# A change to a kernel

A Trainium2 kernel in Tile. Each change is traced through the code before it is run; then its result is given, and at the end why.

## The reference

~~~python
import math
import jax, jax.numpy as jnp
from jax import lax
import numpy as np
D_MODEL = 1024
BATCH = 1
SEQ = 2048
DEPTH = 1
MIX_WIDTH = D_MODEL
ATT_WIDTH = MIX_WIDTH // 2
POOL_WIDTH = MIX_WIDTH - ATT_WIDTH
HEAD_DIM = 64
N_Q_HEADS = ATT_WIDTH // HEAD_DIM
N_KV_HEADS = 2
Q_PER_KV = N_Q_HEADS // N_KV_HEADS
KV_WIDTH = N_KV_HEADS * HEAD_DIM
Q_BLOCK = 128
GRID_W = 64
AXIS_ROPE_DIM = HEAD_DIM // 2
ROPE_THETA = 10000.0
POOL_WINDOWS = (2, 4, 8, 16)
N_POOL_GROUPS = len(POOL_WINDOWS)
POOL_GROUP_DIM = POOL_WIDTH // N_POOL_GROUPS
IN_PROJ_WIDTH = ATT_WIDTH + 2 * KV_WIDTH + POOL_WIDTH
D_FF = 2816
CONV_W = 3
N_MOD = 6
EPS = 1e-6
kernel_name = "hybrid_gqa_pool_convffn_adaln_block"
def rmsnorm(x, g):
    xf = x.astype(jnp.float32)
    y = xf * lax.rsqrt(jnp.mean(xf * xf, axis=-1, keepdims=True) + EPS)
    return (y * g.astype(jnp.float32)).astype(x.dtype)
def axial_rope_tables(T):
    rows = T // GRID_W
    row = jnp.repeat(jnp.arange(rows), GRID_W).astype(jnp.float32)
    col = jnp.tile(jnp.arange(GRID_W), rows).astype(jnp.float32)
    inv = 1.0 / (ROPE_THETA ** (jnp.arange(0, AXIS_ROPE_DIM, 2, dtype=jnp.float32) / AXIS_ROPE_DIM))
    ang_r = row[:, None] * inv[None, :]
    ang_c = col[:, None] * inv[None, :]
    return jnp.cos(ang_r), jnp.sin(ang_r), jnp.cos(ang_c), jnp.sin(ang_c)
def rotate_chunk(u, cos, sin):
    half = AXIS_ROPE_DIM // 2
    u1, u2 = u[..., :half], u[..., half:]
    cos = cos[None, :, None, :]
    sin = sin[None, :, None, :]
    return jnp.concatenate([u1 * cos - u2 * sin, u2 * cos + u1 * sin], axis=-1)
def apply_axial_rope(u, tables):
    cr, sr, cc, sc = tables
    uf = u.astype(jnp.float32)
    out = jnp.concatenate([rotate_chunk(uf[..., :AXIS_ROPE_DIM], cr, sr),
                           rotate_chunk(uf[..., AXIS_ROPE_DIM:], cc, sc)], axis=-1)
    return out.astype(u.dtype)
def blocked_gqa(q, k, v):
    B, T = q.shape[0], q.shape[1]
    nb = T // Q_BLOCK
    q = q * jnp.asarray(1.0 / math.sqrt(HEAD_DIM), q.dtype)
    qb = q.reshape(B, nb, Q_BLOCK, N_KV_HEADS, Q_PER_KV, HEAD_DIM).transpose(1, 0, 2, 3, 4, 5)
    def one_block(qblk):
        s = jnp.einsum('bqkgd,bskd->bkgqs', qblk, k).astype(jnp.float32)
        p = jax.nn.softmax(s, axis=-1).astype(v.dtype)
        return jnp.einsum('bkgqs,bskd->bqkgd', p, v)
    o = lax.map(one_block, qb)
    return o.transpose(1, 0, 2, 3, 4, 5).reshape(B, T, N_Q_HEADS * HEAD_DIM)
def centred_mean_minus_self(u, w):
    B, T, C = u.shape
    uf = u.astype(jnp.float32)
    S = jnp.concatenate([jnp.zeros((B, 1, C), jnp.float32), jnp.cumsum(uf, axis=1)], axis=1)
    t = jnp.arange(T)
    lo = jnp.maximum(t - w // 2, 0)
    hi = jnp.minimum(t + w // 2 - 1, T - 1)
    win = S[:, hi + 1] - S[:, lo]
    cnt = (hi - lo + 1).astype(jnp.float32)[None, :, None]
    return (win / cnt - uf).astype(u.dtype)
def pool_mixer(u, w_pool, pool_scale):
    B, T, _ = u.shape
    ug = u.reshape(B, T, N_POOL_GROUPS, POOL_GROUP_DIM)
    pooled = jnp.stack([centred_mean_minus_self(ug[:, :, g], POOL_WINDOWS[g])
                        for g in range(N_POOL_GROUPS)], axis=2)
    mixed = jnp.einsum('btgc,gcd->btgd', pooled, w_pool)
    return mixed.reshape(B, T, POOL_WIDTH) * pool_scale
def conv_gated_ffn(h, w_up, conv_w, conv_b, w_down):
    u = h @ w_up
    up = jnp.pad(u, ((0, 0), (1, 1), (0, 0)))
    u = up[:, :-2] * conv_w[0] + up[:, 1:-1] * conv_w[1] + up[:, 2:] * conv_w[2] + conv_b
    gate, val = u[..., :D_FF], u[..., D_FF:]
    return (jax.nn.silu(gate) * val) @ w_down
def setup_inputs(seed: int = 0) -> dict:
    key = jax.random.key(seed)
    ks = jax.random.split(key, 16)
    f32 = jnp.float32
    nrm = lambda k, shape, s: jax.random.normal(k, shape, f32) * s
    return {
        "x": nrm(ks[0], (BATCH, SEQ, D_MODEL), 1.0),
        "c": nrm(ks[1], (BATCH, D_MODEL), 1.0),
        "w_ada": nrm(ks[2], (DEPTH, D_MODEL, N_MOD * D_MODEL), 0.5 * D_MODEL ** -0.5),
        "b_ada": nrm(ks[3], (DEPTH, N_MOD * D_MODEL), 0.01),
        "norm1_g": 1.0 + nrm(ks[4], (DEPTH, D_MODEL), 0.02),
        "w_in": nrm(ks[5], (DEPTH, D_MODEL, IN_PROJ_WIDTH), D_MODEL ** -0.5),
        "q_norm_g": 1.0 + nrm(ks[6], (DEPTH, HEAD_DIM), 0.02),
        "k_norm_g": 1.0 + nrm(ks[7], (DEPTH, HEAD_DIM), 0.02),
        "w_pool": nrm(ks[8], (DEPTH, N_POOL_GROUPS, POOL_GROUP_DIM, POOL_GROUP_DIM), POOL_GROUP_DIM ** -0.5),
        "pool_scale": 1.0 + nrm(ks[9], (DEPTH, POOL_WIDTH), 0.1),
        "w_out": nrm(ks[10], (DEPTH, MIX_WIDTH, D_MODEL), MIX_WIDTH ** -0.5),
        "norm2_g": 1.0 + nrm(ks[11], (DEPTH, D_MODEL), 0.02),
        "w_up": nrm(ks[12], (DEPTH, D_MODEL, 2 * D_FF), D_MODEL ** -0.5),
        "conv_w": nrm(ks[13], (DEPTH, CONV_W, 2 * D_FF), CONV_W ** -0.5),
        "conv_b": nrm(ks[14], (DEPTH, 2 * D_FF), 0.01),
        "w_down": nrm(ks[15], (DEPTH, D_FF, D_MODEL), D_FF ** -0.5),
    }
def reference(x, c, w_ada, b_ada, norm1_g, w_in, q_norm_g, k_norm_g, w_pool, pool_scale,
              w_out, norm2_g, w_up, conv_w, conv_b, w_down):
    B, T, D = x.shape
    tables = axial_rope_tables(T)
    c_act = jax.nn.silu(c)
    for l in range(DEPTH):
        mod = c_act @ w_ada[l] + b_ada[l]
        sh1, sc1, g1, sh2, sc2, g2 = [m[:, None, :] for m in jnp.split(mod, N_MOD, axis=-1)]
        h = rmsnorm(x, norm1_g[l]) * (1.0 + sc1) + sh1
        proj = h @ w_in[l]
        o0 = ATT_WIDTH
        o1 = o0 + KV_WIDTH
        o2 = o1 + KV_WIDTH
        q = proj[..., :o0].reshape(B, T, N_Q_HEADS, HEAD_DIM)
        k = proj[..., o0:o1].reshape(B, T, N_KV_HEADS, HEAD_DIM)
        v = proj[..., o1:o2].reshape(B, T, N_KV_HEADS, HEAD_DIM)
        u_pool = proj[..., o2:]
        q = apply_axial_rope(rmsnorm(q, q_norm_g[l]), tables)
        k = apply_axial_rope(rmsnorm(k, k_norm_g[l]), tables)
        att = blocked_gqa(q, k, v)
        pool = pool_mixer(u_pool, w_pool[l], pool_scale[l])
        mix = jnp.concatenate([att, pool], axis=-1) @ w_out[l]
        x = x + g1 * mix
        h2 = rmsnorm(x, norm2_g[l]) * (1.0 + sc2) + sh2
        x = x + g2 * conv_gated_ffn(h2, w_up[l], conv_w[l], conv_b[l], w_down[l])
    return x
_drawn_inputs = setup_inputs
def setup_inputs(seed=0):
    import zlib
    import numpy as np
    out = dict(_drawn_inputs(seed))
    spreads = {}
    factors = {'b_ada': 5.252,
     'norm1_g': 8.0,
     'q_norm_g': 8.0,
     'k_norm_g': 8.0,
     'pool_scale': 2.97,
     'norm2_g': 8.0,
     'conv_b': 34.441}
    for name, (base, spread) in spreads.items():
        noise = np.random.default_rng([zlib.crc32(name.encode()), seed]).standard_normal(out[name].shape)
        drawn = base * np.exp(spread * noise) if base else spread * noise
        out[name] = __import__('jax').numpy.asarray(drawn.astype(out[name].dtype))
    for name, factor in factors.items():
        out[name] = (out[name] * factor).astype(out[name].dtype)
    return out
~~~

## The kernel

This version passes the check below. Parts that the changes do not touch are left out, as marked.

~~~python
from contextlib import ExitStack
import numpy as np
import concourse.bass as bass
import concourse.tile as tile
from concourse import mybir
from concourse.masks import make_identity
from concourse._compat import with_exitstack
F32 = mybir.dt.float32
F32R = mybir.dt.float32r
AF = mybir.ActivationFunctionType
ALU = mybir.AluOpType
AX = mybir.AxisListType
PSUM = bass.MemoryType.PSUM
P = 128
T = 2048
D = 1024
KD = D // P
NH = 8
HD = 64
NKV = 2
NG = 4
D_FF = 2816
NF = D_FF // P
EPS = 1e-6
BT = 256
NB = T // BT
QC = 512
NC = T // QC
NKT = T // P
HT = 1024
SL = 342
def step(gen, n=1):
    for _ in range(n):
        try:
            next(gen)
        except StopIteration:
            return False
    return True
def drain(gen):
    for _ in gen:
        pass
@with_exitstack
def hybrid_block(ctx: ExitStack, tc: tile.TileContext, x, c, w_ada, b_ada, norm1_g, w_in,
# ... lines 44 to 46 left out
    V, S, G, PE, SP = nc.vector, nc.scalar, nc.gpsimd, nc.tensor, nc.sync
# ... lines 48 to 53 left out
    def rows(v):
        return v.rearrange("(a p) -> a p", p=P)
# ... lines 56 to 64 left out
    const = ctx.enter_context(tc.tile_pool(name="const", bufs=1))
    ident = const.tile([P, P], F32, name="ident")
    make_identity(nc, ident)
    identr = const.tile([P, P], F32R, name="identr")
    V.tensor_copy(out=identr, in_=ident)
    ones = const.tile([P, P], F32, name="ones")
    G.memset(ones, 1.0)
    onesz = const.tile([P, 192], F32, name="onesz")
    G.memset(onesz, 0.0)
    G.memset(onesz[:, 64:128], 1.0)
    onesr = const.tile([P, 192], F32R, name="onesr")
    V.tensor_copy(out=onesr, in_=onesz)
    mhalf = const.tile([P, 16], F32, name="mhalf")
    G.memset(mhalf, -0.5)
    cols = const.tile([P, 256], F32, name="cols")
    mod_c = const.tile([P, 4, KD], F32, name="mod_c")
    CC, CB, CN1, CN2, CPS, CCB, CW = 0, 8, 56, 64, 72, 76, 128
    def wcol(tap, j):
        n = tap * 44 + j
        return cols[:, CW + n:CW + n + 1] if n < 128 else cols[:, 120 + n - 128:121 + n - 128]
    def rstd_of(pool, ss, n, inv):
        r = pool.tile([P, n], F32, tag=f"rstd{n}", name="rstd", bufs=2)
        G.tensor_scalar(out=r, in0=ss, scalar1=inv, scalar2=EPS, op0=ALU.mult, op1=ALU.add)
        G.tensor_tensor(out=r, in0=r, in1=mhalf[:, 0:n], op=ALU.pow)
        return r
    with tc.tile_pool(name="p1", bufs=1) as p1, \
            tc.tile_pool(name="ps1", bufs=1, space=PSUM) as ps1:
        rows_a = p1.tile([P, P], F32, tag="rows", name="rows_a", bufs=2)
# ... lines 93 to 101 left out
        rows_b = p1.tile([P, P], F32, tag="rows", name="rows_b", bufs=2)
        SP.dma_start(out=rows_b, in_=cw[0:128])
        tp = ps1.tile([P, 512], F32, tag="tp", name="tpc", bufs=2)
        PE.transpose(out=tp[:, 0:128], in_=rows_a, identity=ident)
        PE.transpose(out=tp[:, 128:256], in_=rows_b, identity=ident)
        V.tensor_copy(out=cols, in_=tp[:, 0:256])
        cact = const.tile([P, KD], F32, name="cact")
        S.activation(out=cact, in_=cols[:, CC:CC + 8], func=AF.Silu)
        g10 = p1.tile([P, 10, HD], F32, name="g10")
        qkrow = p1.tile([1, 128], F32, name="qkrow")
        SP.dma_start(out=qkrow[:, 0:64], in_=q_norm_g.unsqueeze(0))
        SP.dma_start(out=qkrow[:, 64:128], in_=k_norm_g.unsqueeze(0))
        gq = ps1.tile([P, 512], F32, tag="tp", name="gq", bufs=2)
# ... lines 115 to 117 left out
        def big(tag):
            t = p1.tile([P, KD, BT], F32R, tag=tag, name=f"big_{tag}", bufs=2).bitcast(F32)
            t = t.rearrange("p k t -> p (k t)")
            return [t[:, 0:D], t[:, D:2 * D]]
        def small(tag, shape, dtype=F32R, bufs=1):
            t = p1.tile(shape, dtype, tag=tag, name=f"small_{tag}", bufs=bufs)
            if dtype is F32R:
                t = t.bitcast(F32)
            if len(shape) == 3:
                t = t.rearrange("p a b -> p (a b)")
            elif len(shape) == 4:
                t = t.rearrange("p a b c -> p (a b c)")
            return t[:, 0:D]
        def gen_acc(sec, acc, stage, ahead=2):
            was = []
            def load(k):
                if k < KD:
                    was.append(stage())
                    SP.dma_start(out=was[k], in_=w_ada[k * P:(k + 1) * P, sec * D:(sec + 1) * D])
# ... lines 137 to 148 left out
        def mod_col(sec, slot, acc):
            ps = ps1.tile([P, 512], F32, tag="pu", name=f"mc{sec}", bufs=2)
            for j in range(KD):
                PE.matmul(ps[:, j:j + 1], acc[:, j * P:(j + 1) * P], ones[:, 0:1], start=True, stop=True)
            V.tensor_tensor(out=mod_c[:, slot], in0=ps[:, 0:KD],
                            in1=cols[:, CB + 8 * sec:CB + 8 * sec + 8], op=ALU.add)
        def mod_scale(slot, cn):
            V.scalar_tensor_tensor(out=mod_c[:, slot], in0=mod_c[:, slot], scalar=1.0,
                                   in1=cols[:, cn:cn + 8], op0=ALU.add, op1=ALU.mult)
        def new_acc(sec):
            return p1.tile([P, D], F32, tag="macc", name=f"macc{sec}", bufs=1)
        def stage():
            return p1.tile([P, D], F32, tag="stage", name="stage", bufs=2)
        def gen_col(sec, slot, cn=None):
            acc = new_acc(sec)
            yield from gen_acc(sec, acc, stage)
            for _ in range(4):
                yield
            mod_col(sec, slot, acc)
            if cn is not None:
                mod_scale(slot, cn)
            yield
        def gen_row(sec, slot):
            acc = new_acc(sec)
            yield from gen_acc(sec, acc, stage)
            brow = stage()
            SP.dma_start(out=brow[0:1], in_=b_ada[sec * D:(sec + 1) * D].unsqueeze(0))
            for _ in range(4):
                yield
            for n in range(2):
                ps = ps1.tile([P, 512], F32, tag="pu", name=f"mr{sec}_{n}", bufs=2)
                PE.matmul(ps, ones, acc[:, n * 512:(n + 1) * 512], start=True, stop=False)
                PE.matmul(ps, ones[0:1, :], brow[0:1, n * 512:(n + 1) * 512], start=False, stop=True)
                V.tensor_copy(out=acc[:, n * 512:(n + 1) * 512], in_=ps)
                yield
            if slot == 1:
                SP.dma_start(out=g_scr, in_=acc)
                return
            wss = {}
            ks = (4, 5, 6, 7, 0, 1, 2, 3)
            for i, k in enumerate(ks):
                for k_ in ks[i:i + 2]:
                    if k_ not in wss:
                        wss[k_] = stage()
                        SP.dma_start(out=wss[k_], in_=w_out[k_ * P:(k_ + 1) * P])
                yield
                ws = wss[k]
                V.tensor_tensor(out=ws, in0=ws, in1=acc, op=ALU.mult)
                wh = p1.tile([P, D], F32R, tag="woh", name=f"woh{k}", bufs=1)
                S.copy(out=wh, in_=ws)
                V.tensor_tensor(out=ws, in0=ws, in1=wh.bitcast(F32), op=ALU.subtract)
                SP.dma_start(out=wo_scr[0, k * P:(k + 1) * P], in_=wh.bitcast(F32))
                SP.dma_start(out=wo_scr[1, k * P:(k + 1) * P], in_=ws)
                yield
        hts = {}
        def gen_h(b):
            xns = []
            for t in range(2):
                tok = b * BT + t * P
                xt = p1.tile([P, D], F32, tag="xt", name=f"xt{tok}", bufs=2)
                SP.dma_start(out=xt, in_=x[tok:tok + P])
                xn = p1.tile([P, D], F32, tag="xn", name=f"xn{tok}", bufs=2)
                ss = p1.tile([P, 1], F32, tag="ss", name=f"ss{tok}", bufs=2)
                S.activation(out=xn, in_=xt, func=AF.Square, accum_out=ss)
                r = rstd_of(p1, ss, 1, 1.0 / D)
                V.tensor_scalar(out=xn, in0=xt, scalar1=r, scalar2=None, op0=ALU.mult)
                xns.append(xn)
            yield
            h_hi = p1.tile([P, KD, BT], F32R, tag="h_hi", name=f"h_hi{b}", bufs=2)
            h_lo = p1.tile([P, KD, BT], F32R, tag="h_lo", name=f"h_lo{b}", bufs=2)
            hts[b] = (h_hi, h_lo)
            for kp in range(KD // 2):
                tp = ps1.tile([P, 2, BT], F32, tag="tp", name=f"tp{b}_{kp}", bufs=2)
                hf = p1.tile([P, 2, BT], F32, tag="hf", name=f"hf{b}_{kp}", bufs=2)
                for i in range(2):
                    k = 2 * kp + i
                    for t in range(2):
                        PE.transpose(out=tp[:, i, t * P:(t + 1) * P], in_=xns[t][:, k * P:(k + 1) * P],
                                     identity=ident)
                        yield
                for i in range(2):
                    k = 2 * kp + i
                    S.activation(out=hf[:, i], in_=tp[:, i], func=AF.Identity,
                                 scale=mod_c[:, 0, k:k + 1], bias=mod_c[:, 1, k:k + 1])
                V.tensor_copy(out=h_hi[:, 2 * kp:2 * kp + 2], in_=hf)
                V.tensor_tensor(out=h_lo[:, 2 * kp:2 * kp + 2], in0=hf,
                                in1=h_hi[:, 2 * kp:2 * kp + 2].bitcast(F32), op=ALU.subtract)
        h0 = gen_h(0)
        bufs_a = [stage(), stage()] + big("h_hi") + big("h_lo") + big("h_hi") + big("h_lo")
        acc_sc = small("woh", [P, D])
        acc_sh = new_acc(0)
        it = [0]
        def stage_a():
            it[0] += 1
            return bufs_a[(it[0] - 1) % len(bufs_a)]
        drain(gen_acc(1, acc_sc, stage_a, 8))
        step(h0)
        mod_col(1, 0, acc_sc)
        mod_scale(0, CN1)
        drain(gen_acc(0, acc_sh, stage_a, 8))
        mod_col(0, 1, acc_sh)
        wi_hi = p1.tile([P, KD, 1280], F32R, name="wi_hi")
        wi_lo = p1.tile([P, KD, 1280], F32R, name="wi_lo")
        bufs_w = [stage(), stage(), small("qst", [P, NH, P], F32), small("qhl", [P, NH, 2, HD]),
                  small("mst0", [P, NG, 264]), small("mst1", [P, NG, 264])]
        for n, c0 in enumerate((768, 896, 1024, 1152, 0, 128, 256, 384, 512, 640)):
            ws = bufs_w[n % len(bufs_w)].rearrange("p (k f) -> p k f", k=KD)
            cs = slice(c0, c0 + P)
            SP.dma_start(out=ws, in_=w_in[:, cs].rearrange("(k p) f -> p k f", p=P))
            S.copy(out=wi_hi[:, :, cs], in_=ws)
            V.tensor_tensor(out=wi_lo[:, :, cs], in0=ws, in1=wi_hi[:, :, cs].bitcast(F32), op=ALU.subtract)
            if n == 1:
                drain(h0)
        wp_hi = p1.tile([P, NG, P], F32R, name="wp_hi")
        wp_lo = p1.tile([P, NG, P], F32R, name="wp_lo")
        wps = stage()[:, 0:NG * P].rearrange("p (g d) -> p g d", g=NG)
        SP.dma_start(out=wps, in_=w_pool.rearrange("g c d -> c g d"))
        S.copy(out=wp_hi, in_=wps)
        V.tensor_tensor(out=wp_lo, in0=wps, in1=wp_hi.bitcast(F32), op=ALU.subtract)
        edge = p1.tile([P, NG, 16], F32, name="edge")
        for g in range(NG):
# ... lines 270 to 276 left out
        UW = BT + 24
        prev_u = [None] * NG
        def gen_u(b, us):
            h_hi, h_lo = hts[b]
            last = b == NB - 1
            for g in range(NG):
                u = p1.tile([P, UW], F32, tag=f"u{g}", name=f"u{b}_{g}", bufs=2)
                if b == 0:
                    G.memset(u[:, 0:16], 0.0)
                else:
                    G.tensor_copy(out=u[:, 0:16], in_=prev_u[g][:, BT:BT + 16])
                if last:
                    G.memset(u[:, BT + 16:BT + 24], 0.0)
                ps = ps1.tile([P, 512], F32, tag="pu", name=f"pu{b}_{g}", bufs=2)
                n = 0
                cs = slice(768 + g * P, 768 + (g + 1) * P)
                for k in range(KD):
                    for w_, h_ in ((wi_hi, h_hi), (wi_hi, h_lo), (wi_lo, h_hi)):
                        PE.matmul(ps[:, 0:BT], w_[:, k, cs], h_[:, k], start=n == 0, stop=n == 23)
                        n += 1
                        yield
                S.copy(out=u[:, 16:16 + BT], in_=ps[:, 0:BT])
                prev_u[g] = u
                us.append(u)
        def gen_qkv(b, t, later):
            h_hi, h_lo = hts[b]
            E = V if b == NB - 1 else G
            ts_ = slice(t * P, (t + 1) * P)
            tok = b * BT + t * P
            pa = ps1.tile([P, 512], F32, tag="pq", name=f"pa{tok}", bufs=3)
            pb = ps1.tile([P, 512], F32, tag="pq", name=f"pb{tok}", bufs=3)
            n = 0
            for k in range(KD):
                for h_, w_ in ((h_hi, wi_hi), (h_hi, wi_lo), (h_lo, wi_hi)):
                    PE.matmul(pa[:, 0:384], h_[:, k, ts_], w_[:, k, 0:384], start=n == 0, stop=n == 23)
                    PE.matmul(pb[:, 0:384], h_[:, k, ts_], w_[:, k, 384:768], start=n == 0, stop=n == 23)
                    n += 1
                    yield
            raw = p1.tile([P, 10, HD], F32, tag="raw", name=f"raw{tok}", bufs=1)
            rf = raw.rearrange("p h d -> p (h d)")
            S.copy(out=rf[:, 0:384], in_=pa[:, 0:384])
            S.copy(out=rf[:, 384:640], in_=pb[:, 0:256])
            vst = p1.tile([P, NKV, P], F32R, tag="vst", name=f"vst{tok}", bufs=2)
            for a in range(NKV):
                pv = pb[:, 256 + 64 * a:320 + 64 * a]
                vh = vst[:, a, 64 - 64 * a:128 - 64 * a]
                S.copy(out=vh, in_=pv)
                V.tensor_tensor(out=vst[:, a, 64 * a:64 * a + 64], in0=pv, in1=vh.bitcast(F32),
                                op=ALU.subtract)
            SP.dma_start(out=v_scr[tok:tok + P], in_=vst.bitcast(F32))
            cs_t = p1.tile([P, 2, HD], F32, tag="rope", name=f"rope{tok}", bufs=2)
            SP.dma_start(out=cs_t, in_=rope[tok:tok + P])
            t1 = p1.tile([P, 10, HD], F32, tag="t1", name=f"t1{tok}", bufs=1)
            E.tensor_tensor(out=t1, in0=raw, in1=raw, op=ALU.mult)
            V.tensor_tensor(out=raw, in0=raw, in1=g10, op=ALU.mult)
            ss = p1.tile([P, 10], F32, tag="ss10", name=f"ss10{tok}", bufs=2)
            V.tensor_reduce(out=ss, in_=t1, axis=AX.X, op=ALU.add)
            r = rstd_of(p1, ss, 10, 1.0 / HD)
            V.tensor_tensor(out=raw, in0=raw, in1=r.unsqueeze(2).broadcast_to([P, 10, HD]), op=ALU.mult)
            sn = cs_t[:, 1].rearrange("p (x y i) -> p x y i", x=2, y=2)
            for y in range(2):
                for ax in range(2):
                    o_ = t1.rearrange("p h (x y i) -> p h x y i", x=2, y=2)[:, :, ax, y]
                    i_ = raw.rearrange("p h (x y i) -> p h x y i", x=2, y=2)[:, :, ax, 1 - y]
                    E.tensor_tensor(out=o_, in0=i_, in1=sn[:, ax, y].unsqueeze(1).broadcast_to([P, 10, 16]),
                                    op=ALU.mult)
            E.tensor_tensor(out=raw, in0=raw, in1=cs_t[:, 0].unsqueeze(1).broadcast_to([P, 10, HD]),
                            op=ALU.mult)
            V.tensor_tensor(out=raw, in0=raw, in1=t1, op=ALU.add)
            qhl = p1.tile([P, NH, 2, HD], F32R, tag="qhl", name=f"qhl{tok}", bufs=1)
            V.tensor_copy(out=qhl[:, :, 0], in_=raw[:, 0:8])
            V.tensor_tensor(out=qhl[:, :, 1], in0=raw[:, 0:8], in1=qhl[:, :, 0].bitcast(F32),
                            op=ALU.subtract)
            khl = p1.tile([P, NKV, 4, HD], F32R, tag="khl", name=f"khl{tok}", bufs=1)
            for i in range(2):
                V.tensor_copy(out=khl[:, :, i], in_=raw[:, 8:10])
            V.tensor_tensor(out=khl[:, :, 2], in0=raw[:, 8:10], in1=khl[:, :, 0].bitcast(F32),
                            op=ALU.subtract)
            V.tensor_copy(out=khl[:, :, 3], in_=ones.rearrange("p (a d) -> p a d", a=2))
            later.append((tok, qhl, khl))
        def gen_tr(tok, qhl, khl):
            tr = ps1.tile([P, 4, P], F32R, tag="tr", name=f"trk{tok}", bufs=1)
            for a in range(NKV):
                for i in range(2):
                    PE.transpose(out=tr[:, 2 * i + a],
                                 in_=khl[:, a, 2 * i:2 * i + 2].rearrange("p a d -> p (a d)"),
                                 identity=identr)
                    yield
            kst = p1.tile([P, 2 * NKV, P], F32, tag="kst", name=f"kst{tok}", bufs=1)
            S.copy(out=kst, in_=tr.bitcast(F32))
            SP.dma_start(out=k_scr[:, :, :, tok:tok + P].rearrange("i a p t -> p (i a) t"), in_=kst)
            qst = p1.tile([P, NH, P], F32, tag="qst", name=f"qst{tok}", bufs=1)
            for hb in range(2):
                tr = ps1.tile([P, 4, P], F32R, tag="tr", name=f"tr{tok}_{hb}", bufs=1)
                for h in range(4):
                    PE.transpose(out=tr[:, h], in_=qhl[:, hb * 4 + h].rearrange("p a d -> p (a d)"),
                                 identity=identr)
                    yield
                S.copy(out=qst[:, hb * 4:hb * 4 + 4], in_=tr.bitcast(F32))
            SP.dma_start(out=q_scr[:, :, tok:tok + P].rearrange("h p t -> p h t"), in_=qst)
        def windows(b, us):
            last = b == NB - 1
            nout = BT + (8 if last else 0)
            L = 16 + BT + (8 if last else 0)
            res = []
            for g in range(NG):
                u = us[g]
                w = 2 << g
                src, n = u, L
                for lev in range(g + 1):
                    sh = 1 << lev
                    dst = p1.tile([P, UW], F32, tag=f"win{lev % 2}", name=f"win{b}_{g}_{lev}", bufs=1)
                    G.tensor_tensor(out=dst[:, 0:n - sh], in0=src[:, 0:n - sh], in1=src[:, sh:n], op=ALU.add)
                    src, n = dst, n - sh
                off = 8 - w // 2
                pf = p1.tile([P, 264], F32, tag="pf", name=f"pf{b}_{g}", bufs=1)
                V.scalar_tensor_tensor(out=pf[:, 0:nout], in0=src[:, off:off + nout], scalar=1.0 / w,
                                       in1=u[:, 8:8 + nout], op0=ALU.mult, op1=ALU.subtract)
                fix = []
                if b == 0:
                    fix.append((8, 0))
                if last:
                    fix.append((256, 8))
                for i0, e0 in fix:
                    V.tensor_tensor(out=pf[:, i0:i0 + 8], in0=src[:, off + i0:off + i0 + 8],
                                    in1=edge[:, g, e0:e0 + 8], op=ALU.mult)
                    V.tensor_tensor(out=pf[:, i0:i0 + 8], in0=pf[:, i0:i0 + 8],
                                    in1=u[:, 8 + i0:16 + i0], op=ALU.subtract)
                ph = p1.tile([P, 264], F32R, tag="ph", name=f"ph{b}_{g}", bufs=2)
                pl = p1.tile([P, 264], F32R, tag="pl", name=f"pl{b}_{g}", bufs=2)
                V.tensor_copy(out=ph[:, 0:nout], in_=pf[:, 0:nout])
                V.tensor_tensor(out=pl[:, 0:nout], in0=pf[:, 0:nout], in1=ph[:, 0:nout].bitcast(F32),
                                op=ALU.subtract)
                res.append((ph, pl))
                yield res
        def gen_mix(b, us):
            nout = BT + (8 if b == NB - 1 else 0)
            t0 = b * BT
            mst = [p1.tile([P, NG, 264], F32R, tag=f"mst{i}", name=f"mst{b}_{i}", bufs=1) for i in range(2)]
            wg = windows(b, us)
            res = next(wg)
            for _ in range(3):
                yield
            for g in range(NG):
                if g + 1 < NG:
                    next(wg)
                ph, pl = res[g]
                for _ in range(3):
                    yield
                ps = ps1.tile([P, 512], F32, tag="pu", name=f"pm{b}_{g}", bufs=2)
                for n, (w_, h_) in enumerate(((wp_hi, ph), (wp_hi, pl), (wp_lo, ph))):
                    PE.matmul(ps[:, 0:nout], w_[:, g], h_[:, 0:nout], start=n == 0, stop=n == 2)
                    yield
                sc = cols[:, CPS + g:CPS + g + 1]
                S.mul(out=mst[0][:, g, 0:nout], in_=ps[:, 0:nout], mul=sc)
                V.scalar_tensor_tensor(out=mst[1][:, g, 0:nout], in0=ps[:, 0:nout], scalar=sc,
                                       in1=mst[0][:, g, 0:nout].bitcast(F32), op0=ALU.mult, op1=ALU.subtract)
            i0 = 8 if b == 0 else 0
            for i in range(2):
                SP.dma_start(out=mix_scr[i, :, :, t0 - 8 + i0:t0 - 8 + nout].rearrange("g p t -> p g t"),
                             in_=mst[i][:, :, i0:nout].bitcast(F32))
        def chain(*gens):
            for g in gens:
                yield from g
        late = chain(gen_row(2, 0), gen_col(3, 2), gen_col(4, 3, CN2), gen_row(5, 1))
        old_tr, old_mix = [], None
        for b in range(NB):
            us, later = [], []
            last = b == NB - 1
            nxt = gen_h(b + 1) if not last else iter(())
            tr0 = gen_tr(*old_tr[0]) if old_tr else iter(())
            tr1 = gen_tr(*old_tr[1]) if old_tr else iter(())
            mix = gen_mix(*old_mix) if old_mix else iter(())
            parts = [gen_u(b, us), gen_qkv(b, 0, later), gen_qkv(b, 1, later)]
            if last:
                parts = parts[1:] + parts[:1]
                drain(tr0)
            n = 0
            for _ in chain(*parts):
                n += 1
                if n == 2:
                    step(nxt)
                if last:
                    if n >= 16 and n % 2 == 0:
                        step(tr1)
                    if n >= 10 and n % 2 == 0:
                        step(mix)
                    if n == 90:
                        drain(tr1)
                        drain(mix)
                        tr0 = gen_tr(*later[0])
                    if n > 90 and n % 4 == 0:
                        step(tr0)
                else:
                    if n >= 50 and n % 2 == 0:
                        step(tr0)
                    if n >= 64 and n % 3 == 0:
                        step(nxt)
                    if n == 92:
                        drain(tr0)
                    if n >= 112:
                        step(tr1)
                    if n >= 20 and n % 4 == 1:
                        step(mix)
                if n % 8 == 6:
                    step(late)
            drain(tr0)
            drain(nxt)
            drain(tr1)
            drain(mix)
            old_tr, old_mix = later, (b, us)
            hts.pop(b)
        drain(late)
        drain(gen_tr(*old_tr[1]))
        drain(gen_mix(*old_mix))
    ctx3 = ctx.enter_context(ExitStack())
    with tc.tile_pool(name="po", bufs=1, side="right", reuse_waits="tile") as po, \
            tc.tile_pool(name="ps2", bufs=1, space=PSUM, reuse_waits="tile") as ps2:
        ctx2 = ExitStack()
        px = ctx2.enter_context(tc.tile_pool(name="px", bufs=1, side="right", reuse_waits="tile"))
        p2 = ctx2.enter_context(tc.tile_pool(name="p2", bufs=1, reuse_waits="tile"))
        kA = p2.tile([P, NKV, T], F32R, name="kA")
        kB = p2.tile([P, NKV, T], F32R, name="kB")
        vt = p2.tile([P, NKT, 5 * HD], F32R, name="vt")
        wo_hi = po.tile([P, KD, D], F32R, name="wo_hi")
        wo_lo = po.tile([P, KD, D], F32R, name="wo_lo")
        def load_kv(a):
            for t0, t1 in ((0, T - BT), (T - BT, T)):
                for i, m in enumerate((kA, kB)):
                    G.dma_start(out=m[:, a, t0:t1], in_=k_scr[i, a, :, t0:t1])
            G.dma_start(out=vt[:, :, 192 * a:192 * a + P], in_=v_scr[:, a].rearrange("(n p) d -> p n d", p=P))
        def load_wo(k):
            for i, m in enumerate((wo_hi, wo_lo)):
                G.dma_start(out=m[:, k:k + 4],
                            in_=wo_scr[i, k * P:(k + 4) * P].rearrange("(k p) n -> p k n", p=P))
        V.tensor_copy(out=vt[:, :, 128:192], in_=ones[:, 0:64].unsqueeze(1).broadcast_to([P, NKT, 64]))
        units = [(c_, h) for c_ in range(NC) for h in range(NH)]
        NU = len(units)
        qtiles = {}
        def load_q(u):
            if u >= NU:
                return
            c_, h = units[u]
            qa = p2.tile([P, QC], F32R, tag="qa", name=f"qa{u}", bufs=3)
            qb = p2.tile([P, QC], F32R, tag="qb", name=f"qb{u}", bufs=3)
            cs = slice(c_ * QC, (c_ + 1) * QC)
            G.dma_start(out=qa, in_=q_scr[h, :, cs])
            G.dma_start(out=qb[0:64], in_=q_scr[h, 0:64, cs])
            qtiles[u] = (qa, qb)
        def gen_max(u):
# ... lines 527 to 529 left out
            mx = p2.tile([P, 4, 4], F32, tag="mx", name=f"mx{u}", bufs=2)
            for qt in range(4):
                for j in range(4):
                    ps = ps2.tile([P, 512], F32, tag="mx", name=f"pmx{u}_{qt}_{j}", bufs=2)
# ... lines 534 to 537 left out
            nm = p2.tile([P, 4], F32R, tag="nm", name=f"nm{u}", bufs=2)
            V.tensor_reduce(out=nm, in_=mx, axis=AX.X, op=ALU.max, negate=True)
            row = ps2.tile([P, 512], F32, tag="mx", name=f"row{u}", bufs=2)
            yield
            for qt in range(4):
                PE.matmul(row[0:1, qt * P:(qt + 1) * P], nm[:, qt:qt + 1], identr, start=True, stop=True)
            S.copy(out=qb[64:65, :], in_=row[0:1, :])
            yield
        att = {}
        open_units = {}
        ONE_PE = 2
        def gen_unit(u):
# ... lines 550 to 552 left out
            acc = p2.tile([P, QC], F32, tag="acc", name=f"acc{u}", bufs=1)
            A = ps2.tile([P, 512], F32, tag="A", name=f"A{u}", bufs=1)
            B = ps2.tile([P, 512], F32, tag="B", name=f"B{u}", bufs=1)
            o64 = slice(64 * a, 64 * a + P)
            pend = []
            first = []
            def pv(kt, ph, pl):
                PE.matmul(A, vt[:, kt, 192 * a:192 * a + P], ph, start=kt == 0, stop=kt == NKT - 1)
                PE.matmul(B, vt[:, kt, 64 + 64 * a:192 + 64 * a], pl, start=kt == 0, stop=False)
                if kt >= NKT - ONE_PE:
                    PE.matmul(B, onesr[:, o64], ph, start=False, stop=False)
            for kt in range(NKT):
                ks = slice(kt * P, (kt + 1) * P)
                s = ps2.tile([P, 512], F32, tag="S", name=f"S{u}_{kt}", bufs=3)
                PE.matmul(s, kA[:, a, ks], qa, start=True, stop=False)
                PE.matmul(s, kB[0:65, a, ks], qb[0:65], start=False, stop=True)
                ph = p2.tile([P, QC], F32R, tag="ph", name=f"ph{u}_{kt}", bufs=3)
                pl = p2.tile([P, QC], F32R, tag="pl", name=f"pl{u}_{kt}", bufs=3)
# ... lines 571 to 589 left out
            o1 = p2.tile([P, QC], F32, tag="o1", name=f"o1{u}", bufs=2)
            rb = p2.tile([P, QC], F32, tag="rb", name=f"rb{u}", bufs=1)
            rc = p2.tile([P, 4], F32, tag="rc", name=f"rc{u}", bufs=2)
# ... lines 593 to 603 left out
        def finish(u):
            c_, h = units[u]
            o1, rb, dr = open_units.pop(u)
            if h == 0:
                pool = po if c_ % 2 else px
                att[c_] = pool.tile([P, 4, QC], F32R, tag="atth", name=f"atth{c_}", bufs=1), \
                    pool.tile([P, 4, QC], F32R, tag="attl", name=f"attl{c_}", bufs=1)
            if h % 2 == 0:
                att["f"] = px.tile([P, QC], F32, tag="att", name=f"att{u}", bufs=1)
# ... lines 613 to 620 left out
        def gen_out(c_, half, wait=0):
            cs = slice(c_ * QC, (c_ + 1) * QC)
            if half == 1:
                src = []
                for i in range(2):
                    m = px.tile([P, NG, QC], F32R, tag=f"mix{i}", name=f"mix{i}_{c_}", bufs=1)
# ... lines 627 to 635 left out
            for t in range(4):
                tok = c_ * QC + t * P
                ts_ = slice(t * P, (t + 1) * P)
                for n in range(2):
                    ns = slice(n * 512, (n + 1) * 512)
                    x1 = po.tile([P, 512], F32, tag="x1", name=f"x1{tok}_{n}_{half}", bufs=2)
                    SP.dma_start(out=x1, in_=x[tok:tok + P, ns] if half == 1 else x1_scr[tok:tok + P, ns])
                    ps = ps2.tile([P, 512], F32, tag="misc", name=f"po{tok}_{n}_{half}", bufs=1)
# ... lines 644 to 651 left out
        def gen_ln2(t, x1, xn, hf, ptag, stat):
            tok = t * P
            SP.dma_start(out=x1, in_=x1_scr[tok:tok + P])
            ss = stat.tile([P, 1], F32, tag="ss2", name=f"ss2{tok}", bufs=2)
# ... lines 656 to 661 left out
            for q in range(2):
                tp = ps2.tile([P, 4, P], F32, tag=ptag, name=f"tp2{tok}_{q}", bufs=1 if ptag == "misc" else 3)
# ... lines 664 to 670 left out
        def ln2_early(t):
            xt = px.tile([P, NG, QC], F32R, tag="mix0", name=f"lx{t}", bufs=1)
            ht = px.tile([P, NG, QC], F32R, tag="mix1", name=f"lh{t}", bufs=1)
            xt = xt.bitcast(F32).rearrange("p g t -> p (g t)")
            ht = ht.bitcast(F32).rearrange("p g t -> p (g t)")
            yield from gen_ln2(t, xt[:, 0:D], xt[:, D:2 * D], ht[:, 0:D], "misc", p2)
# ... lines 677 to 717 left out
        pa = ctx3.enter_context(tc.tile_pool(name="pa", bufs=1, reuse_waits="tile"))
        PARTS = ((0, 768, 386), (768, 768, 386), (1536, 512, 258))
        OPS = ("b11", "t2", "b21", "t3", "t1", "t4", "b22")
        def raw4(name):
            return pa.tile([P, D], F32, tag="raw4", name=name, bufs=3)
        def raw2(name):
            return pa.tile([P, 512], F32, tag="raw2", name=name, bufs=3)
        def gen_ops(p, res):
            o0, no, N = PARTS[p]
            t = {}
            for nm in OPS:
                t[nm] = tuple(pa.tile([P, 4, 386], F32R, tag=f"{nm}{i}", name=f"{nm}{i}_{p}", bufs=1)
# ... lines 730 to 734 left out
            for k in range(4):
# ... lines 736 to 748 left out
                b11, b12, b21, b22 = hb[0][:, 0:N], hb[0][:, N:2 * N], hb[1][:, 0:N], hb[1][:, N:2 * N]
                def split(nm, src, eng):
                    h_, l_ = t[nm][0][:, k, 0:N], t[nm][1][:, k, 0:N]
                    if eng is S:
                        S.copy(out=h_, in_=src)
                    else:
                        V.tensor_copy(out=h_, in_=src)
                    V.tensor_tensor(out=l_, in0=src, in1=h_.bitcast(F32), op=ALU.subtract)
# ... lines 757 to 782 left out
    with tc.tile_pool(name="p3", bufs=1, reuse_waits="tile") as p3, \
            tc.tile_pool(name="ps3", bufs=1, space=PSUM, reuse_waits="tile") as ps3:
        SEQ = ("a11", "s2", "a12", "s3", "s1", "a22", "s4")
        def gen_w(p, j, res):
# ... lines 787 to 796 left out
            def split(nm, src):
                h_ = p3.tile([P, 4, P], F32R, tag="whi", name=f"wh_{nm}{p}_{j}", bufs=7)
                l_ = p3.tile([P, 4, P], F32R, tag="wlo", name=f"wl_{nm}{p}_{j}", bufs=7)
                hf, lf = h_.rearrange("p k f -> p (k f)"), l_.rearrange("p k f -> p (k f)")
                S.copy(out=hf, in_=src)
                eng = V if p == 2 and nm in ("s3", "s4") else G
                eng.tensor_tensor(out=lf, in0=src, in1=hf.bitcast(F32), op=ALU.subtract)
                w[nm] = (h_, l_)
# ... lines 805 to 825 left out
        def gen_wd(p, j, res):
            ws = p3.tile([P, D], F32, tag="wds", name=f"wds{p}_{j}", bufs=1)
# ... lines 828 to 830 left out
            for n in range(2):
                src = ws[:, n * 512:(n + 1) * 512]
                h_ = p3.tile([P, 512], F32R, tag="wdh", name=f"wdh{p}_{j}_{n}", bufs=3)
                l_ = p3.tile([P, 512], F32R, tag="wdl", name=f"wdl{p}_{j}_{n}", bufs=3)
# ... lines 835 to 840 left out
        def gen_up(p, j, wres, gres):
# ... lines 842 to 844 left out
            ug = p3.tile([P, 772], F32, tag="ug", name=f"ug{p}_{j}", bufs=1)
            uv = p3.tile([P, 772], F32, tag="uv", name=f"uv{p}_{j}", bufs=1)
            p1s = p3.tile([P, 386], F32, tag="p1s", name=f"p1s{p}_{j}", bufs=1)[:, 0:N]
            w1 = p3.tile([P, 386], F32, tag="w1", name=f"w1{p}_{j}", bufs=1)[:, 0:N]
            w7 = p3.tile([P, 386], F32, tag="w7", name=f"w7{p}_{j}", bufs=1)[:, 0:N]
            def bank(nm):
                return ps3.tile([P, 512], F32, tag="pp", name=f"pp{nm}{p}_{j}", bufs=5)[:, 0:N]
            def prod(ps, a, b):
                (ah, al), (bh, bl) = w[a], o[b]
                i = 0
                for k in range(4):
                    for l_, r_ in ((ah, bh), (ah, bl), (al, bh)):
                        PE.matmul(ps, l_[:, k], r_[:, k, 0:N], start=i == 0, stop=i == 11)
                        i += 1
                        yield
# ... lines 860 to 882 left out
            for gv, u in ((1, uv), (0, ug)):
                fj = gv * NF + j
                t_ = p3.tile([P, 768], F32, tag=f"ac{gv}", name=f"ac{gv}{p}_{j}", bufs=1)[:, 0:no]
# ... lines 886 to 895 left out
            gh = p3.tile([P, 768], F32R, tag="gh", name=f"gh{p}_{j}", bufs=2)[:, 0:no]
            gl = p3.tile([P, 768], F32R, tag="gl", name=f"gl{p}_{j}", bufs=2)[:, 0:no]
# ... lines 898 to 900 left out
        def gen_down(p, j, ys, gres, dres):
# ... lines 902 to 904 left out
            for n in range(2):
                ns = slice(n * 512, (n + 1) * 512)
                dh, dl = wd[n]
                for t in range(no // P):
                    ts_ = slice(t * P, (t + 1) * P)
                    ps = ps3.tile([P, 512], F32, tag="py", name=f"py{p}_{j}_{t}_{n}", bufs=3)
# ... lines 911 to 917 left out
        def finish_part(p, ys):
            o0, no, N = PARTS[p]
            gb = p3.tile([P, D], F32, tag="wds", name=f"gb{p}", bufs=1)
            SP.dma_start(out=gb, in_=g_scr)
            for t in range(no // P):
                tok = o0 + t * P
                xr = raw4(f"xr{p}_{t}")
                SP.dma_start(out=xr, in_=x1_scr[tok:tok + P])
                V.tensor_tensor(out=ys[t], in0=ys[t], in1=gb, op=ALU.mult)
                G.tensor_tensor(out=ys[t], in0=ys[t], in1=xr, op=ALU.add)
                SP.dma_start(out=out[tok:tok + P], in_=ys[t])
# ... lines 929 to 934 left out
        for idx, (p, j) in enumerate(seq):
            if j == 0:
                pys = ys
                ys = [p3.tile([P, D], F32, tag=f"y{t}", name=f"y{p}_{t}", bufs=1)
# ... lines 939 to 956 left out
            if j == 0 and p > 0:
                finish_part(p - 1, pys)
                ys = [p3.tile([P, D], F32, tag=f"y{t}", name=f"y{p}_{t}", bufs=1)
# ... lines 960 to 965 left out
_INS = ["x", "c", "w_ada", "b_ada", "norm1_g", "w_in", "q_norm_g", "k_norm_g", "w_pool", "pool_scale",
        "w_out", "norm2_g", "w_up", "conv_w", "conv_b", "w_down"]
def _rope_table():
    f32 = np.float32
    row = np.repeat(np.arange(T // 64), 64).astype(f32)
    col = np.tile(np.arange(64), T // 64).astype(f32)
# ... lines 972 to 982 left out
def kernel(**inputs):
# ... lines 984 to 987 left out
    for name in _INS:
        a = np.ascontiguousarray(inputs[name])
        arrays[f"in_{name}_dram"] = a
        args.append(nc.dram_tensor(f"in_{name}_dram", a.shape, mybir.dt.from_np(a.dtype),
# ... lines 992 to 994 left out
    args.append(nc.dram_tensor("in_rope_dram", tab.shape, F32, kind="ExternalInput").ap())
    args.append(nc.dram_tensor("out_0_dram", (1, T, D), F32, kind="ExternalOutput").ap())
# ... lines 997 to 1001 left out
~~~

## The check

Each version is built for the chip and then run in the instruction-level simulator with its race detector on. The run must end, and the outputs must be finite and agree with the reference within bounds. A version can fail by a data race, a semaphore race, a deadlock, NaN or inf, wrong values, a read of memory that it has not written, or a refusal by the build. The simulator fills memory that was never written with NaN and refuses most reads of bytes that still belong to an earlier tile. Tile gives a tile its slot at its first write; tiles of one tag take their slots in the order in which the code first writes them, while other ready work may be reordered; a deadlock over slots is found when the kernel is built. The race detector takes semaphore waits and drains, with what follows from them, as order. Queue order serves between TensorE's matmuls and transposes, except in the row-tile case below; on another engine it does not order a compute instruction's write after an earlier compute instruction's read, whatever the distance. It also counts as data races, when nothing orders them, two engines on one PSUM bank and 32-partition quadrant, reads included; two matmuls from different row tiles of one tiling mode into one bank and quadrant; and two Pool instructions in which different Q7 cores both read or both write the same 16 partitions, the cores being counted from each operand's start partition. A wait on an engine's compute instruction covers its earlier compute instructions. Most reads of SBUF or PSUM bytes last written under another tensor's name are refused, padding included.

## Change 1, to the kernel above

~~~diff
--- before.py
+++ after.py
@@ -230,7 +230,7 @@
                     k = 2 * kp + i
                     S.activation(out=hf[:, i], in_=tp[:, i], func=AF.Identity,
                                  scale=mod_c[:, 0, k:k + 1], bias=mod_c[:, 1, k:k + 1])
-                V.tensor_copy(out=h_hi[:, 2 * kp:2 * kp + 2], in_=hf)
+                S.copy(out=h_hi[:, 2 * kp:2 * kp + 2], in_=hf)
                 V.tensor_tensor(out=h_lo[:, 2 * kp:2 * kp + 2], in0=hf,
                                 in1=h_hi[:, 2 * kp:2 * kp + 2].bitcast(F32), op=ALU.subtract)
         h0 = gen_h(0)
@@ -298,9 +298,8 @@
                 S.copy(out=u[:, 16:16 + BT], in_=ps[:, 0:BT])
                 prev_u[g] = u
                 us.append(u)
-        def gen_qkv(b, t, later):
+        def gen_qkv(b, t, chains):
             h_hi, h_lo = hts[b]
-            E = V if b == NB - 1 else G
             ts_ = slice(t * P, (t + 1) * P)
             tok = b * BT + t * P
             pa = ps1.tile([P, 512], F32, tag="pq", name=f"pa{tok}", bufs=3)
@@ -312,7 +311,7 @@
                     PE.matmul(pb[:, 0:384], h_[:, k, ts_], w_[:, k, 384:768], start=n == 0, stop=n == 23)
                     n += 1
                     yield
-            raw = p1.tile([P, 10, HD], F32, tag="raw", name=f"raw{tok}", bufs=1)
+            raw = p1.tile([P, 10, HD], F32, tag="raw", name=f"raw{tok}", bufs=2)
             rf = raw.rearrange("p h d -> p (h d)")
             S.copy(out=rf[:, 0:384], in_=pa[:, 0:384])
             S.copy(out=rf[:, 384:640], in_=pb[:, 0:256])
@@ -326,13 +325,20 @@
             SP.dma_start(out=v_scr[tok:tok + P], in_=vst.bitcast(F32))
             cs_t = p1.tile([P, 2, HD], F32, tag="rope", name=f"rope{tok}", bufs=2)
             SP.dma_start(out=cs_t, in_=rope[tok:tok + P])
+            chains.append((b, tok, raw, cs_t))
+        def gen_rope(b, tok, raw, cs_t, res):
+            E = V if b == NB - 1 else G
             t1 = p1.tile([P, 10, HD], F32, tag="t1", name=f"t1{tok}", bufs=1)
-            E.tensor_tensor(out=t1, in0=raw, in1=raw, op=ALU.mult)
+            S.activation(out=t1, in_=raw, func=AF.Square)
             V.tensor_tensor(out=raw, in0=raw, in1=g10, op=ALU.mult)
+            yield
             ss = p1.tile([P, 10], F32, tag="ss10", name=f"ss10{tok}", bufs=2)
             V.tensor_reduce(out=ss, in_=t1, axis=AX.X, op=ALU.add)
             r = rstd_of(p1, ss, 10, 1.0 / HD)
+            yield
+            yield
             V.tensor_tensor(out=raw, in0=raw, in1=r.unsqueeze(2).broadcast_to([P, 10, HD]), op=ALU.mult)
+            yield
             sn = cs_t[:, 1].rearrange("p (x y i) -> p x y i", x=2, y=2)
             for y in range(2):
                 for ax in range(2):
@@ -342,18 +348,22 @@
                                     op=ALU.mult)
             E.tensor_tensor(out=raw, in0=raw, in1=cs_t[:, 0].unsqueeze(1).broadcast_to([P, 10, HD]),
                             op=ALU.mult)
+            yield
+            yield
             V.tensor_tensor(out=raw, in0=raw, in1=t1, op=ALU.add)
+            khl = p1.tile([P, NKV, 4, HD], F32R, tag="khl", name=f"khl{tok}", bufs=1)
+            for i in range(2):
+                S.copy(out=khl[:, :, i], in_=raw[:, 8:10])
+            V.tensor_tensor(out=khl[:, :, 2], in0=raw[:, 8:10], in1=khl[:, :, 0].bitcast(F32),
+                            op=ALU.subtract)
+            S.copy(out=khl[:, :, 3], in_=ones.rearrange("p (a d) -> p a d", a=2))
+            yield
             qhl = p1.tile([P, NH, 2, HD], F32R, tag="qhl", name=f"qhl{tok}", bufs=1)
-            V.tensor_copy(out=qhl[:, :, 0], in_=raw[:, 0:8])
+            S.copy(out=qhl[:, :, 0], in_=raw[:, 0:8])
             V.tensor_tensor(out=qhl[:, :, 1], in0=raw[:, 0:8], in1=qhl[:, :, 0].bitcast(F32),
                             op=ALU.subtract)
-            khl = p1.tile([P, NKV, 4, HD], F32R, tag="khl", name=f"khl{tok}", bufs=1)
-            for i in range(2):
-                V.tensor_copy(out=khl[:, :, i], in_=raw[:, 8:10])
-            V.tensor_tensor(out=khl[:, :, 2], in0=raw[:, 8:10], in1=khl[:, :, 0].bitcast(F32),
-                            op=ALU.subtract)
-            V.tensor_copy(out=khl[:, :, 3], in_=ones.rearrange("p (a d) -> p a d", a=2))
-            later.append((tok, qhl, khl))
+            res.append((tok, qhl, khl))
+            yield
         def gen_tr(tok, qhl, khl):
             tr = ps1.tile([P, 4, P], F32R, tag="tr", name=f"trk{tok}", bufs=1)
             for a in range(NKV):
@@ -386,7 +396,8 @@
                 for lev in range(g + 1):
                     sh = 1 << lev
                     dst = p1.tile([P, UW], F32, tag=f"win{lev % 2}", name=f"win{b}_{g}_{lev}", bufs=1)
-                    G.tensor_tensor(out=dst[:, 0:n - sh], in0=src[:, 0:n - sh], in1=src[:, sh:n], op=ALU.add)
+                    E = V if last else G
+                    E.tensor_tensor(out=dst[:, 0:n - sh], in0=src[:, 0:n - sh], in1=src[:, sh:n], op=ALU.add)
                     src, n = dst, n - sh
                 off = 8 - w // 2
                 pf = p1.tile([P, 264], F32, tag="pf", name=f"pf{b}_{g}", bufs=1)
@@ -404,7 +415,7 @@
                                     in1=u[:, 8 + i0:16 + i0], op=ALU.subtract)
                 ph = p1.tile([P, 264], F32R, tag="ph", name=f"ph{b}_{g}", bufs=2)
                 pl = p1.tile([P, 264], F32R, tag="pl", name=f"pl{b}_{g}", bufs=2)
-                V.tensor_copy(out=ph[:, 0:nout], in_=pf[:, 0:nout])
+                S.copy(out=ph[:, 0:nout], in_=pf[:, 0:nout])
                 V.tensor_tensor(out=pl[:, 0:nout], in0=pf[:, 0:nout], in1=ph[:, 0:nout].bitcast(F32),
                                 op=ALU.subtract)
                 res.append((ph, pl))
@@ -439,56 +450,56 @@
             for g in gens:
                 yield from g
         late = chain(gen_row(2, 0), gen_col(3, 2), gen_col(4, 3, CN2), gen_row(5, 1))
-        old_tr, old_mix = [], None
+        idle = iter(())
+        trs = []
+        ropes = []
+        mix = idle
         for b in range(NB):
-            us, later = [], []
+            us, chains = [], []
             last = b == NB - 1
-            nxt = gen_h(b + 1) if not last else iter(())
-            tr0 = gen_tr(*old_tr[0]) if old_tr else iter(())
-            tr1 = gen_tr(*old_tr[1]) if old_tr else iter(())
-            mix = gen_mix(*old_mix) if old_mix else iter(())
-            parts = [gen_u(b, us), gen_qkv(b, 0, later), gen_qkv(b, 1, later)]
+            nxt = gen_h(b + 1) if not last else idle
+            parts = [gen_u(b, us), gen_qkv(b, 0, chains), gen_qkv(b, 1, chains)]
             if last:
                 parts = parts[1:] + parts[:1]
-                drain(tr0)
+            w0 = 0 if last else 96
+            rope_g = ropes.pop(0) if ropes else idle
+            tr_g = idle
             n = 0
             for _ in chain(*parts):
                 n += 1
                 if n == 2:
                     step(nxt)
-                if last:
-                    if n >= 16 and n % 2 == 0:
-                        step(tr1)
-                    if n >= 10 and n % 2 == 0:
-                        step(mix)
-                    if n == 90:
-                        drain(tr1)
-                        drain(mix)
-                        tr0 = gen_tr(*later[0])
-                    if n > 90 and n % 4 == 0:
-                        step(tr0)
-                else:
-                    if n >= 50 and n % 2 == 0:
-                        step(tr0)
-                    if n >= 64 and n % 3 == 0:
-                        step(nxt)
-                    if n == 92:
-                        drain(tr0)
-                    if n >= 112:
-                        step(tr1)
-                    if n >= 20 and n % 4 == 1:
-                        step(mix)
+                if chains:
+                    ropes.append(gen_rope(*chains.pop(), trs))
+                slow = w0 <= n < w0 + 48
+                if n % (4 if slow else 9) == 0 and not step(rope_g) and ropes:
+                    rope_g = ropes.pop(0)
+                    step(rope_g)
+                if n % (2 if slow else 4) == 0 and not step(tr_g) and trs:
+                    tr_g = gen_tr(*trs.pop(0))
+                    step(tr_g)
+                if not last and n >= 64 and n % 3 == 0:
+                    step(nxt)
+                if n >= 12 and n % (2 if slow else 4) == 1:
+                    step(mix)
                 if n % 8 == 6:
                     step(late)
-            drain(tr0)
             drain(nxt)
-            drain(tr1)
             drain(mix)
-            old_tr, old_mix = later, (b, us)
+            drain(rope_g)
+            while chains:
+                ropes.append(gen_rope(*chains.pop(), trs))
+            if last:
+                while ropes or trs:
+                    if trs:
+                        drain(gen_tr(*trs.pop(0)))
+                    if ropes:
+                        drain(ropes.pop(0))
+            drain(tr_g)
+            mix = gen_mix(b, us)
             hts.pop(b)
         drain(late)
-        drain(gen_tr(*old_tr[1]))
-        drain(gen_mix(*old_mix))
+        drain(mix)
     ctx3 = ctx.enter_context(ExitStack())
     with tc.tile_pool(name="po", bufs=1, side="right", reuse_waits="tile") as po, \
             tc.tile_pool(name="ps2", bufs=1, space=PSUM, reuse_waits="tile") as ps2:
~~~

### Trace

1. The diff by hunk.
 - `gen_h`: the `h_hi` write moves from Vector to Scalar.
 - `gen_qkv`: the third argument becomes `chains`, `E` goes, and `raw` goes to `bufs=2`. The tail ends with `chains.append((b, tok, raw, cs_t))`.
 - New `gen_rope`: tags `t1`, `ss10`, `rstd10`, `khl`, `qhl` (one buffer each, except two for `ss10` and `rstd10`). Square and the hi copies go to Scalar, `khl` comes before `qhl`, and there are eight yields.
 - `windows`: the adds run on Vector for the last block, and the `ph` copy on Scalar.
 - Driver loop: lists `trs` and `ropes`, generators `rope_g`, `tr_g`, `mix`, new step rates, new draining at the end.

2. Does `S.copy(out=h_hi[...], in_=hf)` keep the hi/lo split? `h_lo` is `hf` minus the `h_hi` actually stored, so any rounding on Scalar is taken back by the low part. Operands are SBUF, a Scalar write of F32R already occurs for `wi_hi`, and `hf` is written whole by the two Identity activations before the copy. The same argument covers `ph`/`pl`, `qhl` and `khl`. Tile puts in the semaphores between the engines, the same-engine Scalar pair included.

3. Space: `raw` grows by 10*64*4 = 2560 bytes per partition. Added up for pools `const` and `p1`, printed tiles:
 - `const`: 3*512 + 2*768 + 64 + 1024 + 128 + 32 = 4320.
 - `wi_hi`, `wi_lo` 81920; `h_hi`, `h_lo` 32768; `macc` 4096; `stage` 8192; `xt`, `xn` 16384; `hf` 4096; `rows` 1024; `g10` 2560; `qkrow` 512; `woh` 4096; `wp` 4096; `edge` 256. Sum 160000.
 - `u0..3` 8960; `raw` 5120; `vst` 2048; `rope` 1024; `t1` 2560; small statistics, padded to 32 bytes, 64+64+128+128 = 384; `qhl` 4096; `khl` 2048; `kst` 2048; `qst` 4096; `win` 2240; `pf` 1056; `ph`, `pl` 4224; `mst` 8448. Sum 48352.
 - Total 212672. The Trainium skill's page on SBUF puts usable space at about 208 KiB, 212992 bytes. So hardly anything remains, a few hundred bytes at most. Left-out lines (93 to 101, 115 to 117, 137 to 148, 270 to 276) could hold another tile; that cannot be settled here. On printed tiles it fits.

4. When do the rope chains start? A normal block has `gen_u` with 4*24 = 96 yields and two `gen_qkv` of 24, so n runs 1 to 144. The tail of the first `gen_qkv` runs after n=120, and its chain enters `ropes` at n=121. The tail of the second runs after n=144, and `while chains:` takes it. At no time are two chains waiting, so `chains.pop()` cannot reverse an order.

5. Block 0: `rope_g` is `idle`; at 124 it becomes the chain of token tile 0 (slow, n%4). Steps come at 124, 128, 132, 136, 140, and at 144 by n%9: six of eight. `drain(rope_g)` finishes it, so `trs` holds tile 0 and `ropes` holds tile 1.

6. A middle block, b=3: `rope_g` is the previous second tile, stepped at 9, 18, ..., 72. `khl` is written at the seventh step, n=63, and `qhl` and `res.append` follow at 72. `tr_g` takes the previous first tile at n=4; `gen_tr` yields 4+8 = 12 times, at 4 to 48, and ends at 52. Thus the new `khl` at 63 is written after the transposes that read the old one, also in code order. At 72 the second tile's `gen_tr` begins: 72, 76, 80, 84, 88, 92, 96, then every second n, last yield 106, end at 108. The next chain starts at 124 and six steps never reach `khl`; the drain does. So `khl`, `qhl`, `kst`, `qst` and `tr` see strictly alternating tenants.

7. Could the last block break this? There `while ropes or trs:` drains a fresh `gen_tr` before `drain(tr_g)`. Were `tr_g` stopped within its first four transposes, the new `tr` tile would wait for the old one's copy into `kst`, whose slot is ordered after the new tile's: a cycle. So run it. Block 7 starts with `ropes` = [b6 second], `trs` = [b6 first], slow for n<48.
 - `tr_g` (b6 first): 2 to 24, ends 26.
 - `rope_g` (b6 second): 4 to 32, `khl` at 28, append at 32. Tr starts at 32: eight steps to 46, then 48, 52, 56, 60, ends 64.
 - Chain b7 first enters at n=25, starts at 36: 36, 40, 44, 54, 63, 72, `khl` at 81, append at 90. 81 is after 64.
 - Its `gen_tr`: starts 92, every fourth n, twelfth yield at 136, ends at 140.
 - Chain b7 second enters at 49, starts at 99 and has its sixth step at 144; `drain(rope_g)` finishes it. Its `khl` comes after 136.
 At the final loop `tr_g` is exhausted, and `trs` has one entry, which is drained whole. The suspected cycle does not occur.

8. Is a `raw` or `cs_t` slot reclaimed too early? Both have two buffers. For b=3, `raw` of the first tile comes after n=120, when b2's second chain ended at 72. The second tile's comes after 144 with only the first tile alive. In block 7 the first `raw` comes after n=24: b6 second is alive, b6 first done. The second comes after 48: b6 second ended by 36. Two suffice.

9. Values in `gen_rope`: `t1` is the square of raw before the g10 product, as Scalar reads `raw` and Vector then rewrites it. That write after a read crosses engines, and Tile tracks it. The sum goes to `ss`, then `t1` is overwritten by the four sine products, which cover all (ax, y) quarters, and `raw` by the cosine; the sum comes last. `E` follows the chain's own `b`. All four `khl` slots are written before the transposes: 0, 1 and 3 by Scalar, 2 by Vector.

10. `windows` on Vector: `dst` and `src` alternate `win0`/`win1` or `u`, so there is no overlap; each read range [sh, n) was written by the previous level. The Pool operands left all start at partition 0, so no two different cores share partitions.

11. `mix`: block 0 has `idle`; later blocks drain it before rebinding to `gen_mix(b, us)`. `u` of block b takes the slot of block b-2, whose mix was drained in b-1. `pu` still has two buffers with three users, but mix, late and `gen_u` do not depend on each other's open tile, so ready work can free one. PSUM stays at 2+2+3+1 = 8 banks.

12. Tail: all `gen_tr`, then `drain(late)`, then `drain(mix)` for block 7; every q, k and mix column gets written before the next phase. The forecast is a pass. The riskiest new access is the write of `khl` for a new tile at one buffer, closed by the counts of steps 6 and 7; the narrow space total is the remaining doubt.

Verdict before the run: it passes the check (chance of passing: 82 in 100).

### Result

The version passed the check.

## Why change 1 passed

A near version produced NaN or inf:

~~~text
NonfiniteError: q_scr_57 has 32768 nan elements, 50%
~~~

From that version to this one:

~~~diff
--- before.py
+++ after.py
@@ -488,4 +488,6 @@
             drain(mix)
             drain(rope_g)
+            while chains:
+                ropes.append(gen_rope(*chains.pop(), trs))
             if last:
                 while ropes or trs:
~~~

The easiest place to break is the end of a block. In blocks 0 to 6 `parts` ends with the second `gen_qkv`, and its `chains.append((b, tok, raw, cs_t))` stands after that generator's last `yield`. The `for _ in chain(*parts):` loop therefore stops, after n = 144, without reaching `if chains:` again. The next block rebinds `us, chains = [], []`. Only `while chains:` with `ropes.append(gen_rope(*chains.pop(), trs))` hands that token tile on.

The near version lacks exactly those two lines. The second tile of blocks 0 to 6 then gets no `gen_rope`, hence no `gen_tr` and no `q_scr` or `k_scr` write. Block 7 escapes, because its `gen_u` comes last and the loop picks up both chains.

The message fits. A `qa` load covers 128 rows by 512 tokens, 65536 elements. Its 512 tokens hold four 128-token tiles, and in the first three chunks two are missing: 2 × 128 × 128 = 32768, or 50%. The load `G.dma_start(out=qa, in_=q_scr[h, :, cs])` is likely the reader. The rule comes from the check: memory never written holds NaN.

On a chip. No chip run of this version is shown, and a pass in the simulator leaves that open.

The trace in hindsight. Step 4 decided it: "The tail of the second runs after n=144, and `while chains:` takes it" names the loop whose absence gave the NaN. Recounted, steps 3 and 5 to 8 hold: 212672 bytes with very little to spare; six of eight rope steps in block 0; `khl` at 63 and `gen_tr` from 72 to 108 in block 3; ends at 64 and 140 in block 7. The pass settles the doubt of step 3 over left-out tiles and that of step 11 over three users of `pu`, whose claim that they "do not depend on each other's open tile" was asserted without being traced. Step 12 ranked `khl` reuse as riskiest; the near run shows the hand-over of the last chain as another break point.

To carry over. When a generator's result is handed over by code after its last `yield` and the driver collects it inside the loop body, check that the last generator's result is also collected after the loop ends, before the list is rebound. Count the scratch tiles written per block against the tiles later read.
